# A change to a kernel

A Trainium2 kernel in raw Bass. Each change is traced through the code before it is run; then its result is given, and at the end why.

## The inputs

From the reference program:

~~~python
D_MODEL = 1024
BATCH = 1
SEQ = 256
DEPTH = 2
GRID_W = 64
CTX_LEN = 256
N_EVEN = (DEPTH + 1) // 2
N_ODD = DEPTH // 2
EPS = 1e-6
A_CH = D_MODEL // 2
CONV_K = 31
B_CH = D_MODEL // 2
B_HEADS = 8
B_HD = B_CH // B_HEADS
CHUNK = 128
IN_E = 2 * A_CH + 2 * B_CH
QK_NOPE = 128
QK_ROPE = 64
V_HD = 128
MLA_HEADS = D_MODEL // V_HD
Q_RANK = 384
KV_RANK = 256
IN_O = Q_RANK + KV_RANK + QK_ROPE
ROPE_AXIS = QK_ROPE // 2
ROPE_FREQS = ROPE_AXIS // 2
ROPE_BASE = 10000.0
Q_BLOCK = 128
ATTN_SCALE = (QK_NOPE + QK_ROPE) ** -0.5
D_FF = 2816
N_EXPERTS = 8
TOP_K = 2
D_EXPERT = 3584
DEPTH_2 = 1
HEAD_DIM = 64
ATTN_SCALE_2 = HEAD_DIM ** -0.5
SWA_HEADS = 8
SWA_KV_HEADS = 2
SWA_WINDOW = 128
SWA_Q = SWA_HEADS * HEAD_DIM
SWA_KV = SWA_KV_HEADS * HEAD_DIM
SSM_WIDTH = 512
SSM_GROUP = 16
SSM_GROUPS = SSM_WIDTH // SSM_GROUP
SSM_STATE = 64
DT_MIN = 0.001
DT_MAX = 0.1
MOBA_HEADS = 8
MOBA_KV_HEADS = 2
MOBA_BLOCK = 256
MOBA_TOPK = 3
MOBA_Q_CHUNK = 64
MOBA_Q = MOBA_HEADS * HEAD_DIM
def setup_inputs(seed=0):
    out = dict(first_inputs(seed))
    for name, value in second_inputs(seed + 1).items():
        if name != "x":
            out[name + "_2"] = value
    return out
def setup_inputs(seed=0):
    import zlib
    import numpy as np
    out = dict(_drawn_inputs(seed))
    spreads = {}
    factors = {'e_conv_b': 8.0,
     'e_ln_a_g': 7.093,
     'e_ln_a_b': 7.167,
     'e_ln_v_g': 8.0,
     'e_ln_v_b': 8.0,
     'e_b_s': 8.0,
     'o_g_q': 8.0,
     'o_g_kv': 8.0,
     'norm_mix_2': 5.911,
     'sinks_2': 77.425,
     'lam_re_2': 64.0,
     'lam_im_2': 37.52,
     'log_step_2': 39.384,
     'b_re_2': 52.28,
     'b_im_2': 53.024,
     'c_re_2': 52.872,
     'c_im_2': 51.68,
     'norm_ffn_2': 8.721,
     'norm_final_2': 22.541}
    for name, (base, spread) in spreads.items():
        noise = np.random.default_rng([zlib.crc32(name.encode()), seed]).standard_normal(out[name].shape)
        drawn = base * np.exp(spread * noise) if base else spread * noise
        out[name] = __import__('jax').numpy.asarray(drawn.astype(out[name].dtype))
    for name, factor in factors.items():
        out[name] = (out[name] * factor).astype(out[name].dtype)
    return out
~~~

## The kernel

This version passes the check below. Parts that the changes do not touch are left out, as marked.

~~~python
from contextlib import ExitStack
import numpy as np
# ... lines 3 to 8 stand in the diff
AX = mybir.AxisListType.X
P = 128
D = 1024
T = 256
KT = D // P
# ... lines 14 to 18 left out
MLA_HEADS = 8
# ... lines 20 to 23 left out
FT = D_FF // P
N_EXPERTS = 8
D_EXPERT = 3584
ET = D_EXPERT // P
SPARE = 2 * T // (P + 1)
N_ITEMS = N_EXPERTS + SPARE
# ... lines 30 to 33 left out
SSM_TILES = 16
SSM_L = 128
FF2 = 4096
SLOPES = 2.0 ** (-8.0 * np.arange(1, N_HEADS2 + 1) / N_HEADS2)
RING = 3
SLOT = 4096
# ... lines 40 to 43 left out
UPS, DOWNS = D_EXPERT // 256, ET // 4
PER_EXPERT = UPS + DOWNS
# ... lines 46 to 48 left out
N_SECOND = 32
def parts(n):
# ... lines 51 to 62 stand in the diff
        out[name] = (at, at + n)
        at += n
    return out, at
# ... lines 66 to 80 left out
X_MIX0, X_FFN0, X_MIX1, X_MOE, X_MIX2, X_FFN2 = (KT * i for i in range(1, 7))
# ... lines 82 to 94 left out
def build(nc, A, out):
    with ExitStack() as ctx:
        def sb(name, *shape, dt=F32):
            return ctx.enter_context(nc.sbuf_tensor(name, list(shape), dt))
        def sem(name):
            return ctx.enter_context(nc.semaphore(name))
# ... lines 101 to 109 left out
        s_ssm_in = sem("ssm_in")
# ... lines 111 to 121 left out
        s_x_updated = sem("x_updated")
# ... lines 123 to 146 left out
        s_lat_ready = sem("lat_ready")
# ... lines 148 to 154 left out
        s_q_ready = sem("q_ready")
# ... lines 156 to 165 left out
        s_wo_ready = sem("wo_ready")
        s_logits_ready = sem("logits_ready")
        s_htok_t = sem("htok_t")
        s_htok_sb = sem("htok_sb")
        s_gap_ready = sem("gap_ready")
        s_gap_exp = sem("gap_exp")
# ... lines 172 to 189 stand in the diff
        s_ssm_f = sem("ssm_f")
        s_ssm_expanded = sem("ssm_expanded")
        s_e_ready = sem("e_ready")
        s_bb_t = sem("bb_t")
        s_bb_sb = sem("bb_sb")
# ... lines 195 to 218 left out
        s_diag_ready = sem("diag_ready")
        w_in = [s_w_in0, s_w_in1, s_w_in2]
        w2_in = [s_w2_in0, s_w2_in1, s_w2_in2]
        psum = ctx.enter_context(nc.psum_tensor("psum", [P, 8, 512], F32))
        def bank(b):
            return psum[:, b, :]
        def bank2(b):
            return psum[:, b, :].rearrange("p (s t) -> p s t", s=2)
        ring = sb("ring", P, RING, SLOT)
        X = sb("X", P, 2, KT, T)
        H = sb("H", P, 2, KT, T)
        const = sb("const", P, N_CONST)
        param = sb("param", P, N_PARAM)
        ones = sb("ones", P, P)
        mod = sb("mod", P, DEPTH, 48, 2)
        gain = sb("gain", P, 4, KT, 2)
# ... lines 235 to 249 stand in the diff
        def pr(name):
# ... lines 251 to 256 stand in the diff
        vln = reg(10496, 4, 512)
        sig = reg(12544, 4, 512)
# ... lines 259 to 270 left out
        q_n, q_r = reg(6400, KT, T), reg(8448, KT, T)
        k_n = reg(10496, KT, 2, T)
# ... lines 273 to 294 stand in the diff
        u_T = reg(9728, 4, T)
        p2, pT2 = reg(10752, 2, 384), reg(11520, 2, 384)
        ssm_w = reg(12288, 2, 2, T)
        ssm_t = reg(13312, 2, 2, T)
        ssm_h = reg(14336, 2, 4, T)
        diag_d = reg(16384, 4, P)
# ... lines 301 to 305 left out
        def sm(at, *shape):
            v = small[:, at:at + int(np.prod(shape))]
            if len(shape) == 2:
                v = v.rearrange("p (a b) -> p a b", a=shape[0])
            return v
        v_stats, v_mv, v_rs = sm(0, 4, 6), sm(24, 4, 2), sm(32, 4)
        row_max, neg_max, row_sum = sm(36, 4), sm(40, 4), sm(44, 4)
        logits, work8, eq8 = sm(48, 2, 8), sm(64, 2, 8), sm(80, 2, 8)
        first8, second8 = sm(96, 2, 8), sm(112, 2, 8)
        mask8, gate8, rank8 = sm(128, 2, 8), sm(144, 2, 8), sm(160, 2, 8)
# ... lines 316 to 328 stand in the diff
            width = width or SLOT // k
            return v[:, 0:k * width].rearrange("p (k n) -> p k n", k=k)
        def cols(w, c, n, rows=None):
# ... lines 332 to 334 left out
        def _(sp):
            sp.dma_start(const[:, :], A["const"]).then_inc(s_small_in, 16)
            sp.dma_start(param[:, :], A["param"]).then_inc(s_small_in, 16)
            sp.dma_start(X[:, :, :, :], A["x"].rearrange("p (s k t) -> p s k t", s=2, k=KT)).then_inc(s_x_in, 16)
            sp.dma_start(mixer_small, A["mixer"]).then_inc(s_mixer_in, 16)
            def put_in(n, dst, src):
                sp.dma_start(dst, src).then_inc(w_in[n % RING], 16)
# ... lines 342 to 391 left out
            for q in range(2):
                sp.wait_ge(s_lat_ready, 3 * (q + 1))
                put_in(CH_UQ + q, slot(CH_UQ + q, 3, 768), cols(A["o_w_uq"][0], 768 * q, 768))
            sp.wait_ge(s_v_ready, 8)
# ... lines 396 to 416 stand in the diff
            for s in range(SPARE):
                with sp.If(n_items > N_EXPERTS + s):
                    e = sp.value_load(item_list[0:1, s:s + 1], min_val=0, max_val=N_EXPERTS - 1)
# ... lines 420 to 423 left out
            sp.wait_ge(s_x_updated, X_MIX1 + 1)
# ... lines 425 to 452 left out
            sp.dma_start(out, H[:, 0, :, :].rearrange("p k t -> p (k t)")).then_inc(s_out_stored, 16)
            sp.wait_ge(s_out_stored, 16)
        @block.tensor
        def _(pe):
            def group(dst, pairs):
                for i, (lhsT, rhs) in enumerate(pairs):
                    mm = pe.matmul(dst, lhsT, rhs, start=(i == 0), stop=(i == len(pairs) - 1))
                return mm
# ... lines 461 to 474 left out
            def ada_three(layer, first, j, ready):
                def turn(q):
                    pe.wait_ge(s_ada_row, 12 * layer + j + q + 1)
                    for i in range(4):
                        mm = pe.matmul(psum[:, 2, bass.ds(8 * (j + q) + 2 * i, 2)], ada_rows[0:2, q, i * P:(i + 1) * P],
                                       ident[0:2, 0:2], start=True, stop=True)
                    mm.then_inc(s_ada_cols, 1)
# ... lines 482 to 565 left out
            for half in range(2):
                for g in range(3):
                    n = CH_DOWN + 3 * half + g
                    k0, k1 = 8 * g, min(8 * g + 8, FT)
# ... lines 570 to 618 left out
            for h in range(MLA_HEADS):
                n = CH_UQ + h // 4
                if h % 4 == 0:
                    pe.wait_ge(w_in[n % RING], landed(n))
# ... lines 623 to 629 left out
                group(bank(h % 4)[0:64, T:2 * T], [(w[:, k, c + P:c + P + ROPE], q_lat[:, 0, k, :]) for k in range(3)]
                      ).then_inc(s_q_ready, 1)
# ... lines 632 to 666 left out
            pe.wait_ge(s_o_sb, MLA_HEADS)
            for i in range(8):
                n = CH_WO + i // 4
                if i % 4 == 0:
                    pe.wait_ge(w_in[n % RING], landed(n))
                c = (i % 4) * P
# ... lines 673 to 680 stand in the diff
                mm = group(bank(0)[:, 8 * t:8 * t + 8], [(H[:, 0, k, t * P:(t + 1) * P],
                           pr("router").rearrange("p (k e) -> p k e", k=KT)[:, k, :]) for k in range(KT)])
            mm.then_inc(s_logits_ready, 1)
            for i in range(4):
                for j in range(4):
                    t, k = divmod(4 * i + j, KT)
                    mm = pe.transpose(psum[:, 1 + i, j * P:(j + 1) * P], H[:, 0, k, t * P:(t + 1) * P], ident)
                mm.then_inc(s_htok_t, 1)
            pe.wait_ge(s_masks_ready, 1)
# ... lines 690 to 752 stand in the diff
                n, kind, c, _ = PROJ[t]
# ... lines 754 to 779 left out
            def state_output(j):
                pe.wait_ge(s_hs_ready, 4 * (j + 1))
                pe.wait_ge(s_diag_ready, 1)
# ... lines 783 to 789 stand in the diff
                lo = 64 * (a % 2)
                return q[:, (a % 8) // 2, :], k, v, slice(lo, lo + 64), (a % 8) // 4
            def scores(a):
                q, k, _, rows, g = head_parts(a)
# ... lines 794 to 796 left out
                pe.matmul(bank(a % 2)[:, P:P + T], q[rows, P:T], k[rows, g, :], start=True, stop=True).then_inc(s_as_ready, 1)
# ... lines 798 to 804 left out
            def values(a):
                _, _, v, rows, g = head_parts(a)
# ... lines 807 to 812 left out
                group(psum[rows, 3, 0:P], [(w[0], pt[0])])
# ... lines 814 to 819 stand in the diff
                if r < ROUNDS:
# ... lines 821 to 858 left out
            for i in range(8):
# ... lines 860 to 863 left out
                group(bank(i)[:, 0:T], [(slot(n)[:, k, c:c + P], mixed[:, k, :]) for k in range(KT)]).then_inc(s_wout_ready, 1)
            pe.wait_ge(s_x_updated, X_MIX2)
            norm(N_FFN2, sq2)
            h_tiles(N_FFN2)
            def ff1(n, at):
                for i in range(4):
                    pe.wait_ge(s_ff1_free, at + i + 1)
                    group(bank((4 * (n - C2_FF1) + i) % 6)[:, 0:T],
                          [(slot(n)[:, k, i * P:(i + 1) * P], H[:, 0, k, :]) for k in range(KT)]).then_inc(s_ff1_ready, 1)
# ... lines 873 to 900 left out
            pe.wait_ge(s_x_updated, X_FFN2)
# ... lines 902 to 905 left out
        def _(act):
            def norm(n, src, squares, ready, dim):
# ... lines 908 to 914 left out
                act.activation(rstd[:, n % 2, 0:w], bank(7)[:, 0:w], ACT.Sqrt, bias=EPS, scale=1.0 / dim).then_inc(s_norm_std, 1)
            def shift(n):
                kt, sets, _ = NORMS[n]
                layer, at = norm_place(n)
# ... lines 919 to 923 left out
            def updated(base):
                return lambda k: act.wait_ge(s_x_updated, base + k + 1)
# ... lines 926 to 932 stand in the diff
            act.wait_ge(s_ssm_theta2, 1)
# ... lines 934 to 937 left out
            norm(N_MIX0, X, sq, lambda k: act.wait_ge(s_x_in, 16), D)
            def ada_three(at):
                for q in range(RING):
                    act.wait_ge(s_ada_used, at + q + 1)
                    act.activation(ada_rows[0:2, q, :], psum[0:2, ADA_BANKS[q], :], ACT.Copy).then_inc(s_ada_row, 1)
# ... lines 943 to 959 left out
            act.activation(rstd[:, 1, :], bank(0), ACT.Copy, scale=1.0 / 512).then_inc(s_lna_mean, 1)
# ... lines 961 to 964 left out
            act.activation(rstd[:, 0, :], bank(3), ACT.Sqrt, bias=EPS, scale=1.0 / 512).then_inc(s_lna_std, 1)
            for i in range(4):
                act.wait_ge(s_lna_scaled, i + 1)
                act.activation(cat[:, i, :], cat[:, i, :], ACT.Silu, bias=pr("ln_a_b")[:, i:i + 1],
                               scale=pr("ln_a_g")[:, i:i + 1]).then_inc(s_cat_ready, 1)
            norm(N_FFN0, X, sq_ffn, updated(0), D)
            shift(N_FFN0)
            def ffn_silu(at, i):
                act.wait_ge(s_ffn_up, 2 * at + 1)
                act.activation(ffn_s[:, i % 3, :], bank(2 * (i % 3)), ACT.Silu).then_inc(s_ffn_silu, 1)
# ... lines 975 to 981 left out
            for i in range(3):
                act.wait_ge(s_lat_ready, i + 1)
                dst = kv_lat[:, :, i, :] if i < 2 else k_pe[0:64, :, :]
                act.activation(dst, bank2(i) if i < 2 else bank2(2)[0:64], ACT.Copy).then_inc(s_lat_sb, 1)
            for i in range(3):
                act.wait_ge(s_lat_ready, i + 4)
                act.activation(q_lat[:, 0, i, :], bank(3 + i)[:, 0:T], ACT.Copy).then_inc(s_lat_sb, 1)
            norm(N_KV, kv_lat, sq, turned_over, KV_RANK)
            norm(N_Q, q_lat, sq, turned_over, Q_RANK)
            for h in range(MLA_HEADS):
                act.wait_ge(s_kn_ready, h + 1)
                act.activation(k_n[:, h, :, :], bank2(h % 4), ACT.Copy).then_inc(s_kn_sb, 1)
            for h in range(MLA_HEADS):
                act.wait_ge(s_q_ready, h + 1)
                act.activation(q_n[:, h, :], bank(h % 4)[:, 0:T], ACT.Copy)
                act.activation(q_r[0:64, h, :], bank(h % 4)[0:64, T:2 * T], ACT.Copy).then_inc(s_q_sb, 1)
            UNITS = 2 * MLA_HEADS
            for u in range(UNITS + 3):
# ... lines 1000 to 1012 left out
                if u >= 3 and (u - 3) % 2:
                    h = (u - 3) // 2
                    act.wait_ge(s_pv_ready, 2 * h + 2)
                    act.activation(o_T[:, h, :], bank(5 + h % 2)[:, 0:T], ACT.Copy).then_inc(s_o_sb, 1)
            norm(N_MOE, X, sq_moe, updated(X_FFN0), D)
# ... lines 1018 to 1052 stand in the diff
                _, kind, _, (name, i) = PROJ[t]
                act.wait_ge(s_proj_ready, t + 1)
# ... lines 1055 to 1068 left out
            def take_turned(a):
                act.wait_ge(s_apt_ready, a + 1)
                if a >= 2:
                    act.wait_ge(s_ao_ready, a - 1)
# ... lines 1073 to 1078 stand in the diff
                    take(items[0])
                if r >= 2 and r % 2 == 0:
# ... lines 1081 to 1094 left out
                if r:
# ... lines 1096 to 1098 left out
                    act.activation(dst[:, (r - 1) % 4, :], bank(3)[:, 0:T], ACT.Copy).then_inc(s_ao_sb, 1)
# ... lines 1100 to 1105 left out
            def relu(at, i):
                act.wait_ge(s_ff1_ready, at + 1)
# ... lines 1108 to 1115 left out
        def _(dve):
# ... lines 1117 to 1127 left out
            def modulated(n):
                layer, at = norm_place(n)
# ... lines 1130 to 1132 left out
            def add_gated(dst_tile, ready, count, b, layer, at, sets):
# ... lines 1134 to 1137 left out
                i.then_inc(s_x_updated, 1)
            def modulation(layer):
                dve.wait_ge(s_ada_cols, 12 * (layer + 1))
                b = pr("b_ada")[:, 48 * layer:48 * layer + 48]
                dve.tensor_tensor(mod[:, layer, :, :], psum[:, 2, 0:96].rearrange("p (v s) -> p v s", s=2),
                                  b.unsqueeze(2).broadcast_to([P, 48, 2]), ALU.add).then_inc(s_mod_ready, 1)
                dve.drain()
                for w in range(2):
                    i = 2 * layer + w
                    g = pr("norm_g")[:, 8 * i:8 * i + 8]
                    dve.scalar_tensor_tensor(gain[:, i, :, :], mod[:, layer, 24 * w + 8:24 * w + 16, :], 1.0,
                                             g.unsqueeze(2).broadcast_to([P, KT, 2]), ALU.add, ALU.mult)
# ... lines 1150 to 1157 stand in the diff
            sc = [scr[:, i, :] for i in range(10)]
            dve.wait_ge(s_ssm_theta, 1)
# ... lines 1160 to 1326 left out
            dve.tensor_tensor(gap, top2, top1, ALU.subtract).then_inc(s_gap_ready, 1)
            dve.drain()
            dve.sem_inc(s_masks_ready, 1)
# ... lines 1330 to 1349 left out
            for s in range(SPARE):
# ... lines 1351 to 1355 left out
                for table, own in ((item_rank, rank8), (item_mask, mask8), (item_gate, gate8)):
                    dve.drain()
                    dve.tensor_tensor(work8, own, eq8[:, 0:1, :].broadcast_to([P, 2, 8]), ALU.mult)
# ... lines 1359 to 1398 stand in the diff
            def by_chunk(v):
# ... lines 1400 to 1415 left out
            def state_scan(r, c):
                at = slice(c * SSM_L, (c + 1) * SSM_L)
# ... lines 1418 to 1438 left out
                dve.tensor_tensor(h[1], t0, t1, ALU.add).then_inc(s_hs_ready, 1)
# ... lines 1440 to 1466 left out
            dve.wait_ge(s_e_ready, 1)
# ... lines 1468 to 1484 left out
            def add_branch(g, gate0):
# ... lines 1486 to 1489 left out
                dve.tensor_tensor(mixed[:, i, :], mixed[:, i, :], mix_t[:, i % 2, :], ALU.add).then_inc(s_br_free, 1)
# ... lines 1491 to 1498 left out
            def add_bank(i, ready, count):
                dve.wait_ge(ready, count)
                dve.tensor_tensor(X[:, 0, i, :], X[:, 0, i, :], bank(i)[:, 0:T], ALU.add).then_inc(s_x_updated, 1)
# ... lines 1502 to 1504 left out
            def squared(at, i):
                dve.wait_ge(s_ff1_relu, at + 1)
# ... lines 1507 to 1515 left out
            norm(N_END2, X, H, column("norm_final"), s_h_ready)
        @block.gpsimd
# ... lines 1518 to 1525 stand in the diff
            while n < SSM_L:
# ... lines 1527 to 1538 left out
                pool.tensor_tensor(rot_im[:, :, n:2 * n], ta, tb, ALU.add)
# ... lines 1540 to 1547 stand in the diff
            pool.tensor_tensor(quarter[1], b_im, fi, ALU.mult)
# ... lines 1549 to 1551 left out
            pool.tensor_tensor(quarter[0], b_im, fr, ALU.mult)
# ... lines 1553 to 1561 stand in the diff
                for q in range(4):
# ... lines 1563 to 1569 stand in the diff
            "o_exp_w1", "o_exp_w3", "o_exp_w2", "w_in_2", "w_glu_2", "w_o_swa_2", "w_o_ssm_2", "w_o_moba_2", "w_out_2",
            "w_ff1_2", "w_ff2_2"]
def constants():
    f = np.float32
    out = np.zeros((P, N_CONST), f)
    def put(name, v):
# ... lines 1576 to 1597 left out
def pack(v):
# ... lines 1599 to 1610 left out
            "d_skip": tiles(v["d_skip_2"]), "g_q": tiles(v["o_g_q"]), "g_kv": tiles(v["o_g_kv"]), "conv_w": conv,
# ... lines 1612 to 1623 left out
    ssm = np.concatenate([a.reshape(P, -1) for a in raw], axis=1)
    return {"const": constants(), "param": param, "x": x, "mixer": mixer, "ssm": ssm}
def kernel(**inputs):
# ... lines 1627 to 1631 left out
    arrays, A = {}, {}
    for name, value in given.items():
        a = np.ascontiguousarray(value)
        arrays[f"in_{name}"] = a
        A[name] = nc.dram_tensor(f"in_{name}", a.shape, mybir.dt.from_np(a.dtype), kind="ExternalInput").ap()
# ... lines 1637 to 1640 left out
~~~

## The check

Each version is built for the chip and then run in the instruction-level simulator with its race detector on. The run must end, and the outputs must be finite and agree with the reference within bounds. A version can fail by a data race, a semaphore race, a deadlock, NaN or inf, wrong values, a read of memory that it has not written, or a refusal by the build. The simulator fills memory that was never written with NaN and refuses most reads of bytes that still belong to an earlier tile.

## Change 1, to the kernel above

~~~diff
--- before.py
+++ after.py
@@ -3,6 +3,7 @@
 import concourse.bass as bass
 from concourse import mybir
 F32 = mybir.dt.float32
+F32R = mybir.dt.float32r
 I32 = mybir.dt.int32
 ALU = mybir.AluOpType
 ACT = mybir.ActivationFunctionType
@@ -51,12 +52,15 @@
     return 2 if n in TWO_PARTS else 1
 def landed(n):
     return 16 * sum(parts(m) for m in range(n % RING, n + 1, RING))
+QUARTER, SPLIT = SLOT // 4, 4
+QUARTERS, UP_QUARTERS = 4 * PER_EXPERT, 4 * UPS
 def expert_landed(j):
     return 16 * sum(2 if m < UPS else 1 for m in range(j % RING, j + 1, RING))
 FIRST_TOTAL = [landed(N_FIRST - RING + s) for s in range(RING)]
 EXPERT_TOTAL = [expert_landed(PER_EXPERT - RING + s) for s in range(RING)]
 def expert_chunk_ready(it, j):
     return FIRST_TOTAL[j % RING] + expert_landed(j) + it * EXPERT_TOTAL[j % RING]
+REGION = 25600
 def columns(sizes):
     at, out = 0, {}
     for name, n in sizes:
@@ -172,18 +176,25 @@
         s_masks_ready = sem("masks_ready")
         s_rank_ready = sem("rank_ready")
         s_items_ready = sem("items_ready")
+        s_htok_hi = sem("htok_hi")
         s_select_ready = sem("select_ready")
         s_gather_ready = sem("gather_ready")
-        s_gather_sb = sem("gather_sb")
-        s_up_ready = sem("up_ready")
+        s_xg_hi = sem("xg_hi")
+        s_xg_ready = sem("xg_ready")
+        s_put_turned = sem("put_turned")
+        s_put_sb = sem("put_sb")
+        s_split_hi = sem("split_hi")
+        s_split_lo = sem("split_lo")
+        s_quarter_used = sem("quarter_used")
         s_up_silu = sem("up_silu")
-        s_h_free = sem("h_free")
+        s_eh_ready = sem("eh_ready")
         s_ht_ready = sem("ht_ready")
-        s_ht_sb = sem("ht_sb")
-        s_down_used = sem("down_used")
+        s_he_hi = sem("he_hi")
+        s_he_ready = sem("he_ready")
         s_ye_sb = sem("ye_sb")
         s_y_ready = sem("y_ready")
         s_y_added = sem("y_added")
+        s_y_zero = sem("y_zero")
         s_ssm_theta = sem("ssm_theta")
         s_ssm_theta2 = sem("ssm_theta2")
         s_ssm_sin = sem("ssm_sin")
@@ -235,15 +246,8 @@
         rstd = sb("rstd", P, 2, 512)
         silu_c = sb("silu_c", P, KT, 2)
         small = sb("small", P, 400)
-        region = sb("region", P, 25600)
-        def reg(at, *shape):
-            n = int(np.prod(shape))
-            v = region[:, at:at + n]
-            if len(shape) == 2:
-                v = v.rearrange("p (a b) -> p a b", a=shape[0])
-            if len(shape) == 3:
-                v = v.rearrange("p (a b c) -> p a b c", a=shape[0], b=shape[1])
-            return v
+        def ctx_half(t):
+            return t[:, 1].rearrange("p k t -> p (k t)").rearrange("p (i c) -> p i c", i=SSM_TILES)
         def cn(name):
             a, b = CONST_COLS[name]
             return const[:, a:b]
@@ -251,6 +255,22 @@
             a, b = PARAM_COLS[name]
             return param[:, a:b]
         ident = cn("ident")
+        def placed(memory, at, shape):
+            n = int(np.prod(shape))
+            v = memory[:, at:at + n]
+            if len(shape) == 2:
+                v = v.rearrange("p (a b) -> p a b", a=shape[0])
+            if len(shape) == 3:
+                v = v.rearrange("p (a b c) -> p a b c", a=shape[0], b=shape[1])
+            return v
+        item_list = sb("item_list", P, 4, dt=I32)
+        with nc.sbuf_tensor("region", [P, REGION], F32) as region:
+            pass
+        region_r = sb("region_r", P, REGION, dt=F32R)
+        def reg(at, *shape):
+            return placed(region, at, shape)
+        def reg_r(at, *shape):
+            return placed(region_r, at, shape)
         sq = reg(0, KT, 512)
         apad = reg(4096, 4, 2, T + 2 * PAD)
         cat = reg(6400, KT, 512)
@@ -273,22 +293,24 @@
         v_tok = reg(14592, 4, D)
         o_T = reg(18688, KT, T)
         rot_t = reg(20736, KT, T)
-        h_tok = reg(0, 2, D)
-        xg = reg(2048, KT, P)
-        he_T = reg(3072, ET, P)
-        sq_moe = reg(3072, KT, T)
-        e_silu, e_h = reg(6656, 2, 256), reg(7168, 2, 256)
-        ye = reg(7680, D)
-        putT = reg(8704, T)
-        pick, put = reg(8960, 2, P), reg(9216, 2, P)
-        y_T = reg(9472, KT, T)
+        h_hi, h_lo = reg_r(0, 2, D), reg_r(2048, 2, D)
+        x_hi, x_lo = reg_r(4096, KT, P), reg_r(5120, KT, P)
+        he_hi, he_lo = reg_r(6144, ET, P), reg_r(9728, ET, P)
+        w_hi, w_lo = reg_r(13312, SPLIT, QUARTER), reg_r(17408, SPLIT, QUARTER)
+        sq_moe = reg(6144, KT, T)
+        e_silu, e_h = reg(21504, 2, 256), reg(22016, 2, 256)
+        ye = rstd.rearrange("p a b -> p (a b)")
+        putT = reg(22528, T)
+        put = reg(22784, 2, P)
+        pick = reg_r(23040, 2, P)
+        y_T = reg(23296, KT, T)
+        rot_re, rot_im = ctx_half(X), ctx_half(H)
+        tmp_a, tmp_b = reg(22784, 1024), reg(23808, 1024)
         b_wide = reg(11520, 2, SSM_TILES, P)
-        rot_re, rot_im = reg(17408, SSM_TILES, SSM_L), reg(19456, SSM_TILES, SSM_L)
-        tmp_a, tmp_b = reg(21504, 1024), reg(22528, 1024)
-        ssm_raw = reg(23552, 4, SSM_TILES, 16)
+        c_wide = reg(17408, 2, SSM_TILES, P)
+        b_part = reg(0, 4, SSM_TILES, 16)
+        ssm_raw = reg(21504, 4, SSM_TILES, 16)
         bb_T = reg(21504, 2, SSM_TILES, P)
-        c_wide = [X[:, 1].rearrange("p k t -> p (k t)").rearrange("p (i c) -> p i c", i=SSM_TILES),
-                  H[:, 1].rearrange("p k t -> p (k t)").rearrange("p (i c) -> p i c", i=SSM_TILES)]
         gates = reg(0, 24, T)
         qa, ka, va = reg(6144, 4, T), reg(7168, 2, T), reg(7680, 2, P)
         qm, km, vm = reg(7936, 4, T), reg(8960, 2, T), reg(9472, 2, P)
@@ -316,13 +338,12 @@
         top1, top2, where1, gap, g1, g2 = (sm(176 + 2 * i, 2) for i in range(6))
         over8, place8 = sm(188, 8), sm(304, 8)
         chosen_f = sm(312, 4)
-        item_rank, item_mask, item_gate = (sm(316 + 22 * i, 2, N_ITEMS) for i in range(3))
+        item_rank, item_mask, item_gate = (sm(312 + 4 + 24 * i, 2, N_ITEMS + 1) for i in range(3))
         a_max, a_neg, a_sum, a_sink = sm(198, 2, 2), sm(202, 2, 2), sm(206, 2, 2), sm(210, 2, 2)
         sink8 = sm(214, 8)
         mag, f_re, f_im = sm(224, 16), sm(240, 16), sm(256, 16)
         sin1, cos1 = sm(272, 16), sm(288, 16)
         scr = sb("scr", P, 10, 16)
-        item_list = sb("item_list", P, 4, dt=I32)
         block = ctx.enter_context(nc.Block())
         def slot(n, k=KT, width=None):
             v = ring[:, n % RING, :]
@@ -396,21 +417,20 @@
             put_in(CH_WO, slot(CH_WO), cols(A["o_w_o"][0], 0, 512))
             sp.wait_ge(s_q_ready, 4)
             put_in(CH_WO + 1, slot(CH_WO + 1), cols(A["o_w_o"][0], 512, 512))
-            def expert(e, it):
+            def expert(e, it, first=False):
                 for j in range(PER_EXPERT):
-                    if j < RING:
-                        sp.wait_ge(s_down_used, DOWNS * it + DOWNS + j - RING + 1)
-                    elif j < UPS + RING:
-                        sp.wait_ge(s_up_ready, UPS * it + j - RING + 1)
+                    if first and j < RING:
+                        sp.wait_ge(*((s_q_ready, MLA_HEADS), (s_wo_ready, 4), (s_wo_ready, 8))[j])
                     else:
-                        sp.wait_ge(s_down_used, DOWNS * (it + 1) + j - RING - UPS + 1)
+                        sp.wait_ge(s_split_lo, QUARTERS * it + 4 * (j - RING + 1))
                     if j < UPS:
                         up(j, 256 * j, A["o_exp_w1"][0, e], A["o_exp_w3"][0, e])
                     else:
                         d = j - UPS
                         put_in(j, slot(j, 4, D), A["o_exp_w2"][0, e, 512 * d:512 * d + 512, :].rearrange(
                             "(k p) n -> p k n", p=P))
-            with sp.Fori(0, N_EXPERTS) as e:
+            expert(0, 0, first=True)
+            with sp.Fori(1, N_EXPERTS) as e:
                 expert(e, e)
             sp.wait_ge(s_items_ready, 1)
             n_items = sp.value_load(item_list[0:1, 3:4], min_val=N_EXPERTS, max_val=N_ITEMS)
@@ -673,8 +693,7 @@
                 mm = group(bank(i)[:, 0:T], [(slot(n)[:, k, c:c + P], o_T[:, k, :]) for k in range(KT)])
                 mm.then_inc(s_wo_ready, 1)
             pe.wait_ge(s_x_updated, X_MIX1)
-            pe.sem_inc(s_down_used, DOWNS)
-            pe.sem_inc(s_ht_ready, 2)
+            pe.sem_inc(s_quarter_used, SPLIT)
             norm(N_MOE, sq_moe)
             h_tiles(N_MOE)
             for t in range(2):
@@ -690,63 +709,81 @@
             group(bank(5)[:, 0:8], [(cn("tri"), mask8[:, 0, :])])
             group(bank(5)[:, 8:16], [(cn("tri"), mask8[:, 1, :]), (ones[:, :], mask8[:, 0, :])])
             group(bank(5)[:, 16:24], [(ones[:, :], mask8[:, 0, :]), (ones[:, :], mask8[:, 1, :])]).then_inc(s_rank_ready, 1)
-            def expert(it):
+            def product(out, parts, start, stop):
+                for n, (a_hi, a_lo, b_hi, b_lo) in enumerate(parts):
+                    first, last = start and n == 0, stop and n == len(parts) - 1
+                    pe.matmul(out, a_hi, b_hi, start=first, stop=False)
+                    pe.matmul(out, a_hi, b_lo, start=False, stop=False)
+                    mm = pe.matmul(out, a_lo, b_hi, start=False, stop=last)
+                return mm
+            def gather(it):
                 pe.wait_ge(s_select_ready, it + 1)
-                pe.wait_ge(s_y_added, 4 * it + 3)
                 for b in range(2):
                     for j in range(4):
                         k = 4 * b + j
                         mm = group(psum[:, b, j * P:(j + 1) * P],
-                                   [(h_tok[:, t, k * P:(k + 1) * P], pick[:, t, :]) for t in range(2)])
+                                   [(h[:, t, k * P:(k + 1) * P], pick[:, t, :]) for t in range(2) for h in (h_hi, h_lo)])
                     mm.then_inc(s_gather_ready, 1)
+            def turn_put():
                 for t in range(2):
-                    mm = pe.transpose(psum[:, 4, t * P:(t + 1) * P], put[:, t, :], ident)
-                mm.then_inc(s_gather_ready, 1)
-                pe.wait_ge(s_gather_sb, 3 * it + 3)
+                    mm = pe.transpose(psum[:, 6, t * P:(t + 1) * P], put[:, t, :], ident)
+                mm.then_inc(s_put_turned, 1)
+            def expert(it):
                 def turn(j):
-                    pe.wait_ge(s_h_free, UPS * it + j + 3)
-                    pe.wait_ge(s_ht_sb, UPS * it + j + 1)
+                    pe.wait_ge(s_eh_ready, UPS * it + j + 3)
+                    pe.wait_ge(s_he_ready, UPS * it + j + 1)
+                    if j < 2:
+                        pe.wait_ge(s_y_added, 4 * it + 3 + j)
                     for i in range(2):
                         mm = pe.transpose(psum[:, 4 + j % 2, i * P:(i + 1) * P], e_h[:, j % 2, i * P:(i + 1) * P], ident)
                     mm.then_inc(s_ht_ready, 1)
-                for j in range(UPS):
-                    pe.wait_ge(w_in[j % RING], expert_chunk_ready(it, j))
-                    pe.wait_ge(s_h_free, UPS * it + j + 1)
-                    group(bank(2 + j % 2), [(xg[:, k, :], slot(j)[:, k, :]) for k in range(KT)]).then_inc(s_up_ready, 1)
-                    if j:
-                        turn(j - 1)
-                for d in range(DOWNS):
-                    j = UPS + d
-                    pe.wait_ge(w_in[j % RING], expert_chunk_ready(it, j))
-                    if d == 1:
-                        turn(UPS - 1)
-                    pe.wait_ge(s_ht_sb, UPS * it + 2 * d + 4)
-                    for half in range(2):
-                        for k in range(4):
-                            mm = pe.matmul(bank(6 + half), he_T[:, 4 * d + k, :], slot(j, 4, D)[:, k, half * 512:half * 512 + 512],
-                                           start=(d == 0 and k == 0), stop=(d == DOWNS - 1 and k == 3))
-                    mm.then_inc(s_down_used, 1)
+                pe.wait_ge(s_xg_ready, 2 * it + 2)
+                for q in range(QUARTERS):
+                    b = q % SPLIT
+                    pe.wait_ge(s_split_lo, QUARTERS * it + q + 1)
+                    if q < UP_QUARTERS:
+                        j = q // 4
+                        if q % 4 == 0:
+                            pe.wait_ge(s_eh_ready, UPS * it + j + 1)
+                        w = [v[:, b, :].rearrange("p (k n) -> p k n", k=2) for v in (w_hi, w_lo)]
+                        k0 = 2 * (q % 4)
+                        mm = product(bank(j % 2), [(x_hi[:, k0 + k, :], x_lo[:, k0 + k, :], w[0][:, k, :], w[1][:, k, :])
+                                                   for k in range(2)], q % 4 == 0, q % 4 == 3)
+                    else:
+                        i = q - UP_QUARTERS
+                        if i == 0:
+                            pe.wait_ge(s_put_sb, it + 1)
+                        if i % 2 == 0:
+                            pe.wait_ge(s_he_ready, UPS * it + i // 2 + 3)
+                        for half in range(2):
+                            c = slice(512 * half, 512 * half + 512)
+                            mm = product(bank(6 + half), [(he_hi[:, i, :], he_lo[:, i, :], w_hi[:, b, c], w_lo[:, b, c])],
+                                         i == 0, i == ET - 1)
+                    mm.then_inc(s_quarter_used, 1)
+                    if q % 4 == 3 and 7 <= q < UP_QUARTERS + 4:
+                        turn(q // 4 - 1)
+                gather(it + 1)
                 pe.wait_ge(s_ye_sb, 2 * it + 2)
+                pe.wait_ge(s_y_added, 4 * it + 4)
                 for b in range(4):
                     for j in range(2):
                         i = 2 * b + j
-                        mm = pe.matmul(psum[:, b, j * T:(j + 1) * T], ye[:, i * P:(i + 1) * P], putT, start=True, stop=True)
+                        mm = pe.matmul(psum[:, 2 + b, j * T:(j + 1) * T], ye[:, i * P:(i + 1) * P], putT, start=True, stop=True)
                     mm.then_inc(s_y_ready, 1)
+                turn_put()
             pe.wait_ge(s_items_ready, 1)
             pe.wait_ge(s_htok_sb, 4)
+            gather(0)
+            turn_put()
+            pe.wait_ge(s_y_zero, 1)
+            for b in range(4):
+                pe.matmul(bank(2 + b), ones[:, :], y_T[:, 0:2, :].rearrange("p k t -> p (k t)"), start=True, stop=True
+                          ).then_inc(s_y_ready, 1)
             n_items = pe.value_load(item_list[0:1, 3:4], min_val=N_EXPERTS, max_val=N_ITEMS)
             with pe.Fori(0, n_items) as it:
                 expert(it)
             pe.wait_ge(s_x_updated, X_MOE)
             norm(N_END1, sq_moe)
-            pe.wait_ge(s_ssm_expanded, 1)
-            for i in range(8):
-                if i >= 4:
-                    pe.wait_ge(s_bb_sb, i - 3)
-                for j in range(4):
-                    v, k = divmod(4 * i + j, SSM_TILES)
-                    mm = pe.transpose(psum[:, i % 4, j * P:(j + 1) * P], b_wide[:, v, k, :], ident)
-                mm.then_inc(s_bb_t, 1)
             norm(N_MIX2, sq_moe)
             h_tiles(N_MIX2)
             def project(t):
@@ -783,7 +820,7 @@
                 if j:
                     pe.wait_ge(s_y_sb, j)
                 pe.wait_ge(s_ao_sb, 2 * j + 1)
-                pairs = [(c_wide[v][:, 4 * j + i, :], ssm_h[:, v, i, :]) for i in range(4) for v in range(2)]
+                pairs = [(c_wide[:, v, 4 * j + i, :], ssm_h[:, v, i, :]) for i in range(4) for v in range(2)]
                 group(bank(3)[:, T:2 * T], pairs + [(diag_d[:, j, :], u_T[:, j, :])]).then_inc(s_y_psum, 1)
             def head_parts(a):
                 q, k, v = (qa, ka, va) if a < 8 else (qm, km, vm)
@@ -814,6 +851,14 @@
                 group(psum[rows, 3, P:T], [(w[0], pt[1]), (w[1], pt[2])]).then_inc(s_ao_ready, 1)
             for t in CHUNK_ITEMS[C2_A] + CHUNK_ITEMS[C2_B]:
                 project(t)
+            pe.wait_ge(s_ssm_expanded, 1)
+            for i in range(8):
+                if i >= 4:
+                    pe.wait_ge(s_bb_sb, i - 3)
+                for j in range(4):
+                    v, k = divmod(4 * i + j, SSM_TILES)
+                    mm = pe.transpose(psum[:, i % 4, j * P:(j + 1) * P], b_wide[:, v, k, :], ident)
+                mm.then_inc(s_bb_t, 1)
             pe.wait_ge(s_bb_sb, 8)
             for r in range(ROUNDS + 1):
                 items = round_items(r)
@@ -926,7 +971,6 @@
             def turned_over(k):
                 if k == 0:
                     act.drain()
-            act.sem_inc(s_ht_sb, 2)
             act.wait_ge(s_small_in, 32)
             act.activation(silu_c[:, :, :].rearrange("p k s -> p (k s)"), pr("c"), ACT.Silu).then_inc(s_silu_c, 1)
             act.activation(scr[:, 0, :], pr("log_step"), ACT.Exp).then_inc(s_ssm_theta, 1)
@@ -1018,35 +1062,39 @@
             shift(N_MOE)
             for i in range(4):
                 act.wait_ge(s_htok_t, i + 1)
-                act.activation(h_tok[:, i // 2, 512 * (i % 2):512 * (i % 2) + 512], bank(1 + i), ACT.Copy).then_inc(s_htok_sb, 1)
+                act.activation(h_hi[:, i // 2, 512 * (i % 2):512 * (i % 2) + 512], bank(1 + i), ACT.Copy).then_inc(s_htok_hi, 1)
             act.wait_ge(s_gap_ready, 1)
             act.activation(g2, gap, ACT.Exp).then_inc(s_gap_exp, 1)
+            def tokens_hi(it):
+                for b in range(2):
+                    act.wait_ge(s_gather_ready, 2 * it + b + 1)
+                    act.activation(x_hi[:, 4 * b:4 * b + 4, :].rearrange("p k s -> p (k s)"), bank(b), ACT.Copy).then_inc(s_xg_hi, 1)
             def expert(it):
-                for b in range(2):
-                    act.wait_ge(s_gather_ready, 3 * it + b + 1)
-                    act.activation(xg[:, 4 * b:4 * b + 4, :].rearrange("p k s -> p (k s)"), bank(b), ACT.Copy).then_inc(s_gather_sb, 1)
-                act.wait_ge(s_gather_ready, 3 * it + 3)
-                act.activation(putT, bank(4)[:, 0:T], ACT.Copy).then_inc(s_gather_sb, 1)
-                for j in range(UPS + 1):
-                    if j < UPS:
-                        act.wait_ge(s_up_ready, UPS * it + j + 1)
-                        act.activation(e_silu[:, j % 2, :], bank(2 + j % 2)[:, 0:256], ACT.Silu).then_inc(s_up_silu, 1)
-                    if j:
-                        act.wait_ge(s_ht_ready, UPS * it + j + 2)
-                        act.activation(he_T[:, 2 * j - 2:2 * j, :].rearrange("p k s -> p (k s)"),
-                                       bank(4 + (j - 1) % 2)[:, 0:256], ACT.Copy).then_inc(s_ht_sb, 1)
-                act.wait_ge(s_down_used, DOWNS * (it + 2))
+                for q in range(QUARTERS):
+                    j, r = divmod(q, 4)
+                    if r == 0:
+                        act.wait_ge(w_in[j % RING], expert_chunk_ready(it, j))
+                    act.wait_ge(s_quarter_used, QUARTERS * it + q + 1)
+                    act.activation(w_hi[:, q % SPLIT, :], ring[:, j % RING, r * QUARTER:(r + 1) * QUARTER], ACT.Copy
+                                   ).then_inc(s_split_hi, 1)
+                    if q == 5:
+                        act.wait_ge(s_put_turned, it + 1)
+                        act.activation(putT, bank(6)[:, 0:T], ACT.Copy).then_inc(s_put_sb, 1)
+                    if r == 3 and 1 <= j <= UPS:
+                        act.activation(e_silu[:, (j - 1) % 2, :], bank((j - 1) % 2)[:, 0:256], ACT.Silu).then_inc(s_up_silu, 1)
+                    if r == 3 and 2 <= j <= UPS + 1:
+                        act.wait_ge(s_ht_ready, UPS * it + j - 1)
+                        act.activation(he_hi[:, 2 * j - 4:2 * j - 2, :].rearrange("p k s -> p (k s)"),
+                                       bank(4 + j % 2)[:, 0:256], ACT.Copy).then_inc(s_he_hi, 1)
+                act.wait_ge(s_quarter_used, QUARTERS * (it + 1) + SPLIT)
                 act.activation(ye[:, 0:512], bank(6), ACT.Copy).then_inc(s_ye_sb, 1)
+                tokens_hi(it + 1)
             act.wait_ge(s_items_ready, 1)
+            tokens_hi(0)
             n_items = act.value_load(item_list[0:1, 3:4], min_val=N_EXPERTS, max_val=N_ITEMS)
             with act.Fori(0, n_items) as it:
                 expert(it)
             norm(N_END1, X, sq_moe, updated(X_MIX1), D)
-            for i in range(8):
-                act.wait_ge(s_bb_t, i + 1)
-                v, k = divmod(4 * i, SSM_TILES)
-                a = act.activation(bb_T[:, v, k:k + 4, :].rearrange("p k s -> p (k s)"), bank(i % 4), ACT.Copy)
-                a.then_inc(s_bb_sb, 1)
             norm(N_MIX2, X, sq_moe, lambda k: act.wait_ge(s_h_ready, tiles_before(N_END1) + k + 1), D)
             places = {"ka": ka, "va": va, "u": u_T, "qa": qa, "qm": qm, "km": km, "vm": vm, "gate": gates}
             def take(t):
@@ -1073,6 +1121,11 @@
                 act.activation(pT2[:, a % 2, :], bank(2)[:, 0:384], ACT.Copy).then_inc(s_apt_sb, 1)
             for t in CHUNK_ITEMS[C2_A] + CHUNK_ITEMS[C2_B]:
                 take(t)
+            for i in range(8):
+                act.wait_ge(s_bb_t, i + 1)
+                v, k = divmod(4 * i, SSM_TILES)
+                a = act.activation(bb_T[:, v, k:k + 4, :].rearrange("p k s -> p (k s)"), bank(i % 4), ACT.Copy)
+                a.then_inc(s_bb_sb, 1)
             for r in range(ROUNDS + 1):
                 items = round_items(r)
                 if items:
@@ -1150,8 +1203,8 @@
                 dve.drain()
             dve.memset(ones[:, :], 1.0).then_inc(s_ones_ready, 1)
             dve.sem_inc(s_ffn_free, 3)
-            dve.sem_inc(s_h_free, 2)
-            dve.sem_inc(s_y_added, 3)
+            dve.sem_inc(s_eh_ready, 2)
+            dve.sem_inc(s_he_ready, 2)
             dve.sem_inc(s_ff1_free, 6)
             dve.wait_ge(s_small_in, 32)
             lr, li = pr("lam_re"), pr("lam_im")
@@ -1359,40 +1412,75 @@
                     dve.drain()
                     dve.tensor_reduce(table[:, :, N_EXPERTS + s], work8, AX, ALU.add)
                 dve.drain()
-            dve.tensor_scalar(item_rank[:, :, N_EXPERTS:], item_rank[:, :, N_EXPERTS:], float(P), None, ALU.subtract)
+            spare = slice(N_EXPERTS, N_ITEMS)
+            dve.tensor_scalar(item_rank[:, :, spare], item_rank[:, :, spare], float(P), None, ALU.subtract)
+            for table in (item_rank, item_mask, item_gate):
+                dve.memset(table[:, :, N_ITEMS], 0.0)
             dve.tensor_copy(item_list[:, :], chosen_f).then_inc(s_items_ready, 1)
-            dve.memset(y_T, 0.0)
-            for j in range(4):
-                x = dve.tensor_scalar(diag_d[:, j, :], ident, pr("d_skip")[:, j:j + 1], None, ALU.mult)
-            x.then_inc(s_diag_ready, 1)
             dve.tensor_scalar(sink8, pr("sinks"), 1.0 / SCALE2, None, ALU.mult)
             dve.wait_ge(s_items_ready, 1)
             dve.drain()
-            def expert(it):
+            def select(it):
                 for t in range(2):
                     rank, m, g = (v[:, t, bass.ds(it, 1)] for v in (item_rank, item_mask, item_gate))
                     dve.tensor_scalar(pick[:, t, :], cn("iota"), rank, m, ALU.is_equal, ALU.mult)
                     x = dve.tensor_scalar(put[:, t, :], cn("iota"), rank, g, ALU.is_equal, ALU.mult)
                 x.then_inc(s_select_ready, 1)
-                for j in range(UPS):
-                    dve.wait_ge(s_up_silu, UPS * it + j + 1)
-                    dve.wait_ge(s_ht_ready, UPS * it + j + 1)
-                    dve.tensor_tensor(e_h[:, j % 2, :], e_silu[:, j % 2, :], bank(2 + j % 2)[:, 256:512], ALU.mult
-                                      ).then_inc(s_h_free, 1)
-                dve.wait_ge(s_down_used, DOWNS * (it + 2))
+            def tokens_lo(it):
+                for b in range(2):
+                    k = slice(4 * b, 4 * b + 4)
+                    dve.wait_ge(s_xg_hi, 2 * it + b + 1)
+                    dve.tensor_tensor(x_lo[:, k, :].rearrange("p k s -> p (k s)"), bank(b),
+                                      x_hi[:, k, :].rearrange("p k s -> p (k s)").bitcast(F32), ALU.subtract).then_inc(s_xg_ready, 1)
+            def add_y(it, b):
+                y = y_T[:, 2 * b:2 * b + 2, :]
+                dve.wait_ge(s_y_ready, 4 * it + b + 1)
+                dve.tensor_tensor(y, y, bank2(2 + b), ALU.add).then_inc(s_y_added, 1)
+            def expert(it):
+                for q in range(QUARTERS):
+                    j, r = divmod(q, 4)
+                    dve.wait_ge(s_split_hi, QUARTERS * it + q + 1)
+                    dve.tensor_tensor(w_lo[:, q % SPLIT, :], ring[:, j % RING, r * QUARTER:(r + 1) * QUARTER],
+                                      w_hi[:, q % SPLIT, :].bitcast(F32), ALU.subtract).then_inc(s_split_lo, 1)
+                    if r == 3 and 1 <= j <= UPS:
+                        i = j - 1
+                        dve.wait_ge(s_up_silu, UPS * it + i + 1)
+                        dve.tensor_tensor(e_h[:, i % 2, :], e_silu[:, i % 2, :], bank(i % 2)[:, 256:512], ALU.mult
+                                          ).then_inc(s_eh_ready, 1)
+                    if r == 3 and 2 <= j <= UPS + 1:
+                        k = slice(2 * j - 4, 2 * j - 2)
+                        dve.wait_ge(s_he_hi, UPS * it + j - 1)
+                        dve.tensor_tensor(he_lo[:, k, :].rearrange("p k s -> p (k s)"), bank(4 + j % 2)[:, 0:256],
+                                          he_hi[:, k, :].rearrange("p k s -> p (k s)").bitcast(F32), ALU.subtract
+                                          ).then_inc(s_he_ready, 1)
+                    if 2 <= q < 6:
+                        add_y(it, q - 2)
+                    if q == UP_QUARTERS:
+                        select(it + 1)
+                dve.wait_ge(s_quarter_used, QUARTERS * (it + 1) + SPLIT)
                 dve.tensor_copy(ye[:, 512:1024], bank(7)).then_inc(s_ye_sb, 1)
-                for b in range(4):
-                    dve.wait_ge(s_y_ready, 4 * it + b + 1)
-                    dve.tensor_tensor(y_T[:, 2 * b:2 * b + 2, :], y_T[:, 2 * b:2 * b + 2, :], bank2(b), ALU.add).then_inc(s_y_added, 1)
+                tokens_lo(it + 1)
+            dve.wait_ge(s_e_ready, 1)
+            select(0)
+            for i in range(4):
+                v = slice(512 * (i % 2), 512 * (i % 2) + 512)
+                dve.wait_ge(s_htok_hi, i + 1)
+                dve.tensor_tensor(h_lo[:, i // 2, v], bank(1 + i), h_hi[:, i // 2, v].bitcast(F32), ALU.subtract).then_inc(s_htok_sb, 1)
+            tokens_lo(0)
             n_items = dve.value_load(item_list[0:1, 3:4], min_val=N_EXPERTS, max_val=N_ITEMS)
             with dve.Fori(0, n_items) as it:
                 expert(it)
+            for b in range(4):
+                add_y(n_items, b)
             dve.drain()
             for i in range(KT):
                 x = X[:, 0, i, :]
                 dve.scalar_tensor_tensor(x, y_T[:, i, :], mod[:, 1, 40 + i, 0:1], x, ALU.mult, ALU.add).then_inc(s_x_updated, 1)
             norm(N_END1, X, X, column("final_g"), s_h_ready)
             norm(N_MIX2, X, H, column("norm_mix"), s_h_ready)
+            for j in range(4):
+                x = dve.tensor_scalar(diag_d[:, j, :], ident, pr("d_skip")[:, j:j + 1], None, ALU.mult)
+            x.then_inc(s_diag_ready, 1)
             def turns(tab, r, chunks):
                 t = tab[:, 2 * r:2 * r + 2, :]
                 return t.unsqueeze(2).broadcast_to([P, 2, 2, SSM_L]) if chunks else t
@@ -1518,8 +1606,7 @@
         def _(pool):
             pool.memset(apad, 0.0).then_inc(s_pad_zero, 1)
             pool.wait_ge(s_ssm_f, 1)
-            pool.wait_ge(s_x_updated, X_MIX1)
-            pool.dma_start(ssm_raw, A["ssm"].rearrange("p (m i h) -> p m i h", m=4, i=SSM_TILES)).then_inc(s_ssm_in, 16)
+            pool.wait_ge(s_lat_ready, 6)
             pool.tensor_copy(rot_re[:, :, 0], cos1)
             pool.tensor_copy(rot_im[:, :, 0], sin1)
             n = 1
@@ -1540,8 +1627,15 @@
                 n *= 2
             pool.drain()
             pool.sem_inc(s_e_ready, 1)
+            pool.wait_ge(s_x_updated, X_MIX1)
+            pool.memset(y_T, 0.0).then_inc(s_y_zero, 1)
+            pool.wait_ge(s_x_updated, X_MOE)
+            pool.dma_start(ssm_raw, A["ssm"].rearrange("p (m i h) -> p m i h", m=4, i=SSM_TILES)).then_inc(s_ssm_in, 16)
+            for v in range(2):
+                pool.memset(b_wide[:, v, :, :], 0.0)
+                pool.memset(c_wide[:, v, :, :], 0.0)
             pool.wait_ge(s_ssm_in, 16)
-            quarter = [t[:, c:c + 256].rearrange("p (i h) -> p i h", i=SSM_TILES) for t in (tmp_a, tmp_b) for c in (0, 256)]
+            quarter = [b_part[:, i] for i in range(4)]
             fr, fi = (f.unsqueeze(2).broadcast_to([P, SSM_TILES, 16]) for f in (f_re, f_im))
             b_re, b_im = ssm_raw[:, 0], ssm_raw[:, 1]
             pool.tensor_tensor(quarter[0], b_re, fr, ALU.mult)
@@ -1553,9 +1647,6 @@
             pool.tensor_tensor(quarter[1], b_re, fi, ALU.mult)
             pool.drain()
             pool.tensor_tensor(quarter[3], quarter[0], quarter[1], ALU.add)
-            for v in range(2):
-                pool.memset(b_wide[:, v, :, :], 0.0)
-                pool.memset(c_wide[v], 0.0)
             pool.drain()
             for half in range(2):
                 rows = slice(64 * half, 64 * half + 64)
@@ -1563,7 +1654,7 @@
                     c = slice(32 * q + 16 * half, 32 * q + 16 * half + 16)
                     for v in range(2):
                         pool.tensor_copy(b_wide[rows, v, q::4, c], quarter[2 + v][rows, q::4, :])
-                        pool.tensor_scalar(c_wide[v][rows, q::4, c], ssm_raw[rows, 2 + v, q::4, :], 1.0 - 2.0 * v, None, ALU.mult)
+                        pool.tensor_scalar(c_wide[rows, v, q::4, c], ssm_raw[rows, 2 + v, q::4, :], 1.0 - 2.0 * v, None, ALU.mult)
             pool.drain()
             pool.sem_inc(s_ssm_expanded, 1)
 _WEIGHTS = ["w_ada", "e_w_in", "e_w_out", "e_ffn_w1", "e_ffn_w3", "e_ffn_w2", "o_w_in", "o_w_uq", "o_w_ukv", "o_w_o",
~~~

### Trace

1. Hunks in order.
- `F32R`; constants `QUARTER`=1024, `SPLIT`=4, `QUARTERS`=84, `UP_QUARTERS`=56 (UPS=14, DOWNS=7).
- New split and gather semaphores.
- `region` becomes a released tensor, followed by `region_r` of the same size; `item_list` moves earlier.
- The MoE layout changes, `ye` sits on `rstd`, `rot_*` move to the context halves of X and H, and `c_wide` moves to the region.
- The item tables gain one column.
- SP's ring waits use `s_split_lo`.
- PE's expert becomes fp32r three-product quarters; the B transposes move after the first projections.
- ACT and DVE split the weights into high and low halves.
- Pool builds the rotation earlier, zeroes `y_T`, and loads the SSM data after X_MOE.

2. Allocation. `with nc.sbuf_tensor("region", ...)` ends, then `region_r` takes the same 25600 words a partition. No allocation stands between them, so a stack allocator gives the same address, and later tensors sit beyond it. SBUF demand does not grow. Whether a released handle may still be addressed is not printed. That remains a risk of refusal and nothing more definite.

3. fp32r operands. Do both sides of each fp32r matmul have a rounding writer? `h_hi`, `x_hi`, `he_hi` and `w_hi` are written by ACT under F32R names; the `_lo` buffers and `pick` by DVE under F32R names. The subtractions read the high halves through `.bitcast(F32)`. PSUM outputs are at most 512 fp32, one bank. Each DVE subtraction has at most one PSUM input, as the Trainium skill's PSUM page requires. Closed.

4. Item tables. SPARE = 512//129 = 3, so N_ITEMS is 11 and each table takes 24 words: 316, 340, 364, ending at 388 of 400. `select(it + 1)` reaches column 11, which `dve.memset(table[:, :, N_ITEMS], 0.0)` fills before the drain. A smaller `n_items` selects a written spare column. Closed.

5. Ring refill. For j=0 of expert 1, SP waits 84 + 4*(-2) = 76 = 4*19, so chunk 18 of expert 0, the last user of slot 0, has been split. For j=20 it waits 84it+72, which is chunk 17 done. The low split reads the slot last, and follows `s_split_hi`. First expert: slot 0 held the second UQ chunk, free at `s_q_ready` 8; slots 1 and 2 held WO, free at `s_wo_ready` 4 and 8. Closed.

6. Split slots. PE preloads `s_quarter_used` with 4 after X_MIX1. ACT at q waits 84it+q+1, which is quarter q-4 used, the previous owner of `q % SPLIT`. At q=0 of expert 1 it waits 85, or 81 real uses: quarter 80 done, slot 0. At the end it waits 84(it+1)+4: all used. PE waits `s_split_lo` for q+1, and low follows high. Closed.

7. Up projections without an up-ready semaphore. ACT at q=4j+3 reads bank (j-1)%2. It has waited for quarter 4j-1, the last of chunk j-1. PE writes that bank again for chunk j+1 only after `s_eh_ready` UPS*it+j+2, which with the seed of 2 means `e_h` j-1 done. Could `e_silu[(j-1)%2]` still be read by DVE? Chunk j-1's start waited for `e_h` j-3. Could `e_h[(j-1)%2]` still be under transpose? `turn(j-3)` sits after quarter 4j-5 and before 4j-4, and the Trainium skill states matmuls complete in program order; quarter 4j-1 is therefore later. All close.

8. Turns. q=7 gives `turn(0)`, q=59 gives `turn(13)`: fourteen. ACT waits `s_ht_ready` UPS*it+j-1 at j=2..15, matching turn j-2 with no seed; the old seed is gone. DVE reads bank 4+j%2 after `s_he_hi`; turn j waits `s_he_ready` UPS*it+j+1, so turn j-2 has been read. Down quarter i=26 waits UPS*it+16, all fourteen plus the seed. Does `turn(13)` at q=59 deadlock? DVE makes `e_h` 13 at q=59 after its low split, and ACT's silu there needs only quarter 55. Closed.

9. y banks. PE writes banks 2..5 at the end of it; DVE adds them at q=2..5 of the next trip. Turn 0 on bank 4 waits `s_y_added` 4it+3, which is `add_y` b=2; turn 1 on bank 5 waits 4it+4. The first trip's four y results come from ones times zeroed `y_T`, after `s_y_zero`. The last are taken by `add_y(n_items, b)`, counts 4n+1..4n+4, equal to the total. Closed.

10. Banks 0, 1, 6, 7. `gather(it + 1)` overwrites 0 and 1 after `turn(13)` waited for the last `e_h`. ACT and DVE then read them in turn, DVE after `s_xg_hi`. The next up product waits `s_xg_ready` 2it+2. `turn_put` writes bank 6 after `s_ye_sb`; the copy at q=5 gives `s_put_sb`, waited for by the first down product. `select(it+1)` at q=56 overwrites `pick` and `put` only after ACT passed q=5, hence after `s_put_turned`. No collision.

11. `ye` on `rstd`. N_MOE's scaling is over before experts start. N_END1 rewrites `rstd` only after `updated(X_MIX1)`, which follows the last `y_ready`. Closed.

12. Region overlaps. Pool's `tmp_*` (22784 to 24832) overlap `put`, `pick` and `y_T`; DVE waits `s_e_ready` before `select(0)`, and Pool zeroes `y_T` after its own drain. `rot_t` ends at 22784. `b_wide`, `c_wide`, `b_part` and `ssm_raw` replace expert buffers only after X_MOE, which follows every PE read of them except the final put transposes; those read 22784 onward, outside `ssm_raw`, and precede the B transposes on PE. `bb_T` is written after `s_ssm_expanded`. `diag_d` at 16384 to 16896 is clear of `b_wide` and `c_wide`. Closed.

13. Context halves. Pool overwrites X and H set 1 after `s_lat_ready` 6, which follows the PE products over both sets. Later norms and updates named here use set 0 or 256-wide tiles. The set list of each norm is left out. No conflict is printed.

14. Moved B transposes. Could early projections write `gates` at 0 while Pool uses `b_part` at 0..1024, or leave ACT reading banks 0..3? `PROJ`, `CHUNK_ITEMS` and the projection banks are left out. Rounds use 0..3 for attention beside projections, which suggests projections use others. PE and ACT keep the same order, takes first. `PE waits s_bb_sb 8` before the rounds. This stays unproven either way.

15. Forecast. The added waits, counts and overlaps close by number. The riskiest new access is the silu read of bank (j-1)%2 without its own semaphore, closed by `act.wait_ge(s_quarter_used, QUARTERS * it + q + 1)`. What remains is the aliased released handle and the unseen projection table. The likelier result is a pass.

Verdict before the run: it passes the check (chance of passing: 74 in 100).

### Result

The version failed with a data race.

~~~text
RaceCondition: Single-core race (core 0)
WRITE(region) without proper synchronization with prior op READ(region) which is PE instruction #1517, but this WRITE is only synchronized with PE instructions through #1514.
Prior Instruction I-2545 :  PE Matmult out=[dt.float32@psum_set+2560:[[4096, 128], [1, 512]]] in=[dt.float32@region_set+23296:[[25600, 128], [1, 512]], dt.float32@ones_set:[[128, 128], [1, 128]]] start_tensor_calc=True stop_tensor_calc=True tile_size=(128, 128) tile_position=(0, 0)  update:S[y_ready]++1
Current Instruction I-7256 : DVE TensorTensor wait:S[y_ready]>=R[DVE_tmp_7253] out=[dt.float32@region_set+23296:[[25600, 128], [1, 512]]] in=[dt.float32@region_set+23296:[[25600, 128], [1, 512]], dt.float32@psum_set+1024:[[4096, 128], [1, 512]]] op=AluOpType.add  update:S[y_added]++1
~~~

## Trying a fix

The prior instruction is a PE matmul writing `psum_set+2560`, which is bank 5, so `b` is 3. It reads 512 words at `region_set+23296`, tiles 0 and 1 of `y_T`. The current instruction is the DVE addition of bank 2 (`psum_set+1024`) into those same words: `add_y(it, 0)` on the first trip. All four seeding matmuls read `y_T[:, 0:2, :]`, a slice the change fixed for every `b`, yet `add_y(0, 0)` waits only for `s_y_ready` 1, the first matmul. That is #1514; #1517 is three later. So matmuls `b` = 1, 2 and 3 may still read what DVE overwrites. Each matmul should read only the two tiles that its own count releases. That keeps the four counts; delaying every addition to the last count would need another rule in `add_y`. The `ye` matmuls have no such slip, because `ye` is rewritten only after the next trip's quarters.

~~~diff
--- before.py
+++ after.py
@@ -778,5 +778,5 @@
             pe.wait_ge(s_y_zero, 1)
             for b in range(4):
-                pe.matmul(bank(2 + b), ones[:, :], y_T[:, 0:2, :].rearrange("p k t -> p (k t)"), start=True, stop=True
+                pe.matmul(bank(2 + b), ones[:, :], y_T[:, 2 * b:2 * b + 2, :].rearrange("p k t -> p (k t)"), start=True, stop=True
                           ).then_inc(s_y_ready, 1)
             n_items = pe.value_load(item_list[0:1, 3:4], min_val=N_EXPERTS, max_val=N_ITEMS)
~~~

Matmul `b` now reads tiles 2b and 2b+1, exactly those that `add_y(0, b)` writes after `s_y_ready` reaches b+1, so the read precedes the write for each `b`. Pool's memset covers all of `y_T` before `s_y_zero`, so every operand is zero and written. Shapes, banks and counts stay the same. What remains is a later fault that this stop hid, likeliest around the moved B transposes, `b_part` and the left-out projection table. Chance of passing: 73 in 100.

The patched version passed the check.

The run confirms that giving each matmul its own two tiles of `y_T` removes the race, in the simulator only, since the patched version was not run on a chip. The patch cures the fault: the read that raises count b+1 now covers just the tiles that `add_y(0, b)` writes after that count. It adds no wait and gives up no part of the change. The try says that `ye` is rewritten only after the next trip's quarters; after the last trip the next write to those bytes is N_END1's write to `rstd`, which follows the last `s_y_ready`, so the `ye` matmuls are covered there too.

## Why change 1 failed

A wait covers only what its count proves finished, and a compute instruction's write needs every earlier compute instruction that reads the bytes it changes ordered before it, by that count, by another chain of waits or, on the same engine, by an explicit drain. The rule comes from the code and the message. Before the change PE never read `y_T`: DVE zeroed it and added into it, and `dve.sem_inc(s_y_added, 3)` gave the first trip its start without a matmul. On a chip the written bytes are unchanged: Pool zeroed `y_T`, ones times zero is zero, and zero plus zero rewrites zero. So this race changes no value there; what the check refuses, and the patch mends, is the missing order between the reads and the write.

The trace in hindsight. Step 9 went wrong. It says "The first trip's four y results come from ones times zeroed `y_T`, after `s_y_zero`" and closes on counts. It checked that the banks were produced before being added, but not when the operands of those matmuls were released for writing.

Nothing else in the printed code orders the two. DVE reaches q=2 after `tokens_lo(0)` and the first splits, which need `gather(0)` and the seed `s_quarter_used` of 4. The four matmuls come after `gather(0)` on PE, behind `turn_put` and `s_y_zero`, so that path does not cover them.

Step 12 looked at `y_T` only against `tmp_*`. Step 15 carries the error on: "The added waits, counts and overlaps close by number" is false for the wait in `add_y(0, 0)`, and the silu read that it names as riskiest is not the access that failed. The seed count of step 6 holds. Step 2's worry of a build refusal did not come about, since the program ran to the race check.

To carry over. When instructions are added to prime a pipeline, list their input reads as well as their outputs: if several share one input slice and each raises the count by one, the first write to that slice must be ordered after the last of them, by that count, by another wait or, on the same engine, by an explicit drain, or each must read only bytes whose next write is ordered after that read.
